# A change to a kernel

A Trainium2 kernel in Tile for eight cores. Each change is traced through the code before it is run; then its result is given, and at the end why.

## The inputs

From the reference program:

~~~python
D_MODEL = 1024
BATCH = 1
SEQ = 256
DEPTH = 1
HEAD_DIM = 128
H_DELTA = D_MODEL // HEAD_DIM
DK_DELTA = HEAD_DIM
DV_DELTA = HEAD_DIM
CONV_WIDTH = 4
CHUNK = 64
H_DIFF = D_MODEL // HEAD_DIM
DH_DIFF = HEAD_DIM // 2
DV_DIFF = HEAD_DIM
Q_BLOCK = 128
N_BUCKETS = 32
MAX_DISTANCE = 128
N_EXPERTS = 32
TOP_K = 4
D_FF = D_MODEL
SWIGLU_LIMIT = 7.0
SWIGLU_ALPHA = 1.702
EXPERT_BLOCK = 256
EPS = 1e-6
W_DELTA_QK = H_DELTA * DK_DELTA
W_DELTA_V = H_DELTA * DV_DELTA
W_DIFF_QK = H_DIFF * 2 * DH_DIFF
W_DIFF_V = H_DIFF * DV_DIFF
CONV_CH = 2 * W_DELTA_QK + W_DELTA_V
IN_SPLITS = (W_DELTA_QK, W_DELTA_QK, W_DELTA_V, W_DELTA_V, H_DELTA, H_DELTA,
             W_DIFF_QK, W_DIFF_QK, W_DIFF_V, D_MODEL, D_MODEL)
D_IN = sum(IN_SPLITS)
kernel_name = 'hybrid_gdn_diffattn_moe_block'
_drawn_inputs = setup_float32
def setup_float32(seed: int = 0) -> dict:
    key = jax.random.key(0)
    ks = jax.random.split(key, 24)
    def nrm(k, shape, scale):
        return scale * jax.random.normal(k, shape, jnp.float32)
    dt = jnp.exp(jax.random.uniform(ks[5], (DEPTH, H_DELTA), jnp.float32, math.log(1e-3), math.log(1e-1)))
    return {
        'x': nrm(ks[0], (BATCH, SEQ, D_MODEL), 1.0),
        'g_mix': 1.0 + nrm(ks[1], (DEPTH, D_MODEL), 0.02),
        'w_in': nrm(ks[2], (DEPTH, D_MODEL, D_IN), D_MODEL ** -0.5),
        'b_gate': nrm(ks[3], (DEPTH, 2, D_MODEL), 0.1),
        'conv_w': nrm(ks[4], (DEPTH, CONV_WIDTH, CONV_CH), CONV_WIDTH ** -0.5),
        'a_log': jnp.log(jax.random.uniform(ks[6], (DEPTH, H_DELTA), jnp.float32, 1.0, 16.0)),
        'dt_bias': dt + jnp.log(-jnp.expm1(-dt)),
        'g_delta_out': 1.0 + nrm(ks[7], (DEPTH, DV_DELTA), 0.02),
        'q_norm': 1.0 + nrm(ks[8], (DEPTH, DH_DIFF), 0.02),
        'k_norm': 1.0 + nrm(ks[9], (DEPTH, DH_DIFF), 0.02),
        'lambda_q1': nrm(ks[10], (DEPTH, DH_DIFF), 0.1),
        'lambda_k1': nrm(ks[11], (DEPTH, DH_DIFF), 0.1),
        'lambda_q2': nrm(ks[12], (DEPTH, DH_DIFF), 0.1),
        'lambda_k2': nrm(ks[13], (DEPTH, DH_DIFF), 0.1),
        'g_subln': 1.0 + nrm(ks[14], (DEPTH, DV_DIFF), 0.02),
        'rel_bias': nrm(ks[15], (N_BUCKETS, H_DIFF), 0.5),
        'w_o': nrm(ks[16], (DEPTH, D_MODEL, D_MODEL), D_MODEL ** -0.5),
        'g_ffn': 1.0 + nrm(ks[17], (DEPTH, D_MODEL), 0.02),
        'w_router': nrm(ks[18], (DEPTH, D_MODEL, N_EXPERTS), D_MODEL ** -0.5),
        'b_router': nrm(ks[19], (DEPTH, N_EXPERTS), 0.01),
        'w_up': nrm(ks[20], (DEPTH, N_EXPERTS, D_MODEL, 2 * D_FF), D_MODEL ** -0.5),
        'b_up': nrm(ks[21], (DEPTH, N_EXPERTS, 2 * D_FF), 0.02),
        'w_down': nrm(ks[22], (DEPTH, N_EXPERTS, D_FF, D_MODEL), D_FF ** -0.5),
        'b_down': nrm(ks[23], (DEPTH, N_EXPERTS, D_MODEL), 0.02),
    }
def setup_float32(seed=0):
    import zlib
    import numpy as np
    out = dict(_drawn_inputs(seed))
    spreads = {}
    factors = {'lambda_q1': 5.385, 'b_up': 5.65, 'b_down': 6.483, 'g_delta_out': 3.145}
    for name, (base, spread) in spreads.items():
        noise = np.random.default_rng([zlib.crc32(name.encode()), seed]).standard_normal(out[name].shape)
        drawn = base * np.exp(spread * noise) if base else spread * noise
        out[name] = __import__('jax').numpy.asarray(drawn.astype(out[name].dtype))
    for name, factor in factors.items():
        out[name] = (out[name] * factor).astype(out[name].dtype)
    return out
def setup_inputs():
    return {k: jnp.asarray(v).astype(jnp.bfloat16) for k, v in setup_float32(0).items()}
~~~

## The kernel

This version passes the check below. Parts that the changes do not touch are left out, as marked.

~~~python
from contextlib import ExitStack
import numpy as np
import ml_dtypes
import concourse.bass as bass
from concourse import mybir
BF = mybir.dt.bfloat16
HF = mybir.dt.float16
F32 = mybir.dt.float32
A = mybir.AluOpType
ACT = mybir.ActivationFunctionType
AX = mybir.AxisListType
ET = mybir.EngineType
EPS = 1e-6
ALL = [list(range(8))]
SEQ = ["m", "d", "m", "m", "b", "f", "d", "m", "b", "f", "d", "m", "f", "d", "m", "m", "r", "f", "f", "f",
 "mqfl", "mqfl", "mqvfgl", "mvqfgl", "mvqfgl", "mvqfg", "mvqfg", "mvqfgg", "mvqfgg", "mvqfgg", "mvqfgg", "mvqfg", "mfg", "mf", "f",
 "mf", "mf", "f", "m"]
CAP = 64
GATE = 23
NWARM = 11
def input_shard_spec():
    a = ("core_a", "core_b", "hbm")
    return {
        "w_up": (None, a, None, None),
        "w_down": (None, a, None, None),
        "b_up": (None, a, None),
        "b_down": (None, a, None),
        "w_o": (None, a, None),
        "a_log": (None, a),
        "dt_bias": (None, a),
        "rel_bias": (None, a),
    }
def _pack(cols):
    off, o = {}, 0
    for k, v in cols.items():
        off[k] = (o, o + v.shape[1])
        o += v.shape[1]
    return np.concatenate([np.asarray(v, np.float32) for v in cols.values()], 1).astype(np.float16), off
def _consts():
    i = np.arange(128)
    j, q = i[:, None], i[None, :]
    keep, mixc = {}, {}
    keep["ones"] = np.ones((128, 128))
    keep["su"] = (j < q).astype(np.float32)
    keep["sel16"] = (j % 16 == np.arange(16)[None, :]).astype(np.float32)
    for t in range(2):
        keep[f"selr{t}"] = (t * 16 + j % 16 == np.arange(32)[None, :]).astype(np.float32)
    keep["iota"] = np.broadcast_to(np.arange(1, CAP + 1)[None, :], (128, CAP))
    mixc["J"] = np.eye(128)[::-1]
    for n, s in enumerate([1, 2, 4, 8]):
        mixc[f"m{n}"] = -((j // (2 * s) == q // (2 * s)) & (j % (2 * s) < s) & (q % (2 * s) >= s)).astype(np.float32)
    mixc["tri"] = (j <= q).astype(np.float32)
    n = np.arange(256)
    nf = np.maximum(n, 1).astype(np.float32)
    large = 16 + (np.log(nf / np.float32(16)) / np.float32(np.log(8.0)) * np.float32(16)).astype(np.int32)
    bucket = np.where(n < 16, n, np.minimum(large, 31))
    oh = np.zeros((32, 384), np.float32)
    for m in range(256):
        oh[bucket[255 - m], m] = 1
    s4 = np.zeros((4, 4, CAP), np.float32)
    for k in range(4):
        s4[k, k, :] = 1
    bf = ml_dtypes.bfloat16
    return _pack(keep), _pack(mixc), oh.astype(bf), s4.reshape(4, 4 * CAP).astype(bf), np.eye(128).astype(np.float16)
def kernel(tc, ins, outs):
    nc = tc.nc
    V, S, T, G, SP = nc.vector, nc.scalar, nc.tensor, nc.gpsimd, nc.sync
    out = outs[0]
    (ck, koff), (cm, moff), coh, cs4, cid = _consts()
    h_k = nc.inline_tensor(ck, name="cst_k")
    h_m = nc.inline_tensor(cm, name="cst_m")
    h_oh = nc.inline_tensor(coh, name="cst_oh")
    h_s4 = nc.inline_tensor(cs4, name="cst_s4")
    h_id = nc.inline_tensor(cid, name="cst_id")
    def dep(a, b):
        tc.add_manual_dep(
            a.ins, b.ins.name,
            mybir.DependencyInfo(mybir.DependencyClass.Sync, mybir.DependencyReason.DATA), reason="order")
    with ExitStack() as st:
        cp = st.enter_context(tc.sbuf_pool(name="cp", bufs=1))
        wp = st.enter_context(tc.sbuf_pool(name="wp", bufs=28))
        cur = [cp]
        ps = st.enter_context(tc.psum_pool(name="ps", bufs=1))
        def sb(shape, dt, name, tag=None, bufs=None):
            return cur[0].tile(shape, dt, name=name, tag=tag or name, bufs=bufs)
        def x4(shape, dt, name):
            return cp.tile(shape, dt, name=name, tag="x4", bufs=2)
        def big(shape, dt, name):
            return wp.tile(shape, dt, name=name, tag="w")
        def bank(shape, dt, name, tag="b", bufs=8):
            return ps.tile(shape, dt, name=name, tag=tag, bufs=bufs)
        CK = sb([128, ck.shape[1]], HF, "CK")
        ident = sb([128, 128], HF, "ident")
        identb = sb([128, 128], BF, "identb")
        xo = sb([32, 1024], BF, "xo")
        bup = sb([128, 2048], BF, "bup")
        bdn = sb([4, 1024], BF, "bdn")
        s4 = sb([128, 4, CAP], BF, "s4")
        rowT = sb([128, 40], F32, "rowT")
        hgf = sb([128, 8, 128], F32, "hgf")
        hgb = hgf[:].rearrange("p a f -> p (a f)").bitcast(BF).rearrange("p (q t f) -> p q t f", q=4, t=2)
        hgw = sb([128, 2, 32], F32, "hgw")
        x2r = sb([128, 256], F32, "x2r")
        hrowf = sb([128, 128], F32, "hrowf")
        hrow = hrowf[:].bitcast(BF)
        wrow = sb([32, 32], F32, "wrow")
        wrg = sb([128, 8, 32], F32, "wrg")
        wr = sb([128, 8, 32], BF, "wr")
        epsT = sb([128, 1], F32, "epsT")
        gfk = sb([128, 8], BF, "gfk")
        ones = sb([128, 128], HF, "ones")
        br = sb([32, 32], BF, "br")
        mst = ExitStack()
        cur[0] = mst.enter_context(tc.sbuf_pool(name="mx", bufs=1))
        def ckc(n):
            a, b = koff[n]
            return CK[:, a:b]
        nm_ = cm.shape[1]
        CM = sb([128, nm_ + 5 * 128], HF, "CM")
        for n, o in (("tri1", 0), ("bd", 1), ("m4", 2), ("m5", 3), ("m6", 4)):
            moff[n] = (nm_ + o * 128, nm_ + o * 128 + 128)
        def cc(n):
            a, b = moff[n]
            return CM[:, a:b]
        def build_masks():
            G.memset(cc("tri1"), 1.0)
            G.memset(CM[:, nm_ + 128:], 0.0)
            for n, w, v in (("bd", 64, 1.0), ("m6", 64, -1.0), ("m5", 32, -1.0), ("m4", 16, -1.0)):
                for p in range(0, 128, 64 if n == "bd" else 2 * w):
                    c = moff[n][0] + p + (0 if n == "bd" else w)
                    G.memset(CM[p:p + w, c:c + w], v)
        triw = CM[:, moff["tri"][0]:moff["tri"][0] + 256]
        x_sb = x4([128, 2, 1024], BF, "x_sb")
        rows = sb([8, 128], BF, "rows")
        for t in range(2):
            SP.dma_start(out=x_sb[:, t, :], in_=ins["x"][0, t * 128:(t + 1) * 128, :])
        S.dma_start(out=ident[:], in_=h_id[:])
        S.dma_start(out=rows[0:8, :], in_=ins["g_mix"].rearrange("o (k c) -> (o k) c", k=8))
        pid = nc.partition_id()
        rowsB = sb([14, 128], BF, "rowsB")
        wib = [big([128, 2, 8, 128], BF, f"wi{i}") for i in range(5)]
        wi = [wib[i // 2][:, i % 2] for i in range(9)]
        offs = [1024, 0, 2048, 5136, 4112, 6160, 3072, 7184, 8208]
        w3 = ins["w_in"][0].rearrange("(k p) c -> p k c", p=128)
        wba = sb([128, 8, 16], BF, "wba")
        cw = ins["conv_w"][0]
        chain = []
        def load_wi(i):
            d = SP.dma_start(out=wi[i], in_=w3[:, :, bass.ds(pid * 128 + offs[i], 128)])
            if len(chain) >= 3:
                dep(d, chain[-3])
            chain.append(d)
        rowsC = sb([12, 128], BF, "rowsC")
        adt = sb([128, 2], BF, "adt")
        lmb = sb([1, 4, 64], BF, "lmb")
        rb = sb([32, 1], BF, "rb")
        oh = sb([32, 384], BF, "oh")
        wo = sb([128, 1024], BF, "wo")
        S.preload_act_table_set("natural_log_exp_and_others")
        load_wi(0)
        for g in (1, 0, 2):
            G.dma_start(out=rowsC[4 * g:4 + 4 * g, :], in_=cw[:, bass.ds(pid * 128 + g * 1024, 128)])
        SP.dma_start(out=wba[:], in_=w3[:, :, 4096:4112])
        G.dma_start(out=adt[:, 0:1], in_=ins["a_log"][:, :].partition_broadcast(128)[:, 0, :])
        G.dma_start(out=adt[:, 1:2], in_=ins["dt_bias"][:, :].partition_broadcast(128)[:, 0, :])
        SP.dma_start(out=CM[:, 0:nm_], in_=h_m[:])
        build_masks()
        G.dma_start(out=rb[:], in_=ins["rel_bias"][:, :])
        load_wi(3)
        G.dma_start(out=oh[:], in_=h_oh[:])
        for i, n in enumerate(["q_norm", "k_norm"]):
            for m in range(2):
                G.dma_start(out=rowsB[8 + i:9 + i, m * 64:(m + 1) * 64], in_=ins[n][:, :])
        V.memset(bup[:], 0.0)
        V.memset(s4[:], 0.0)
        load_wi(4)
        SP.dma_start(out=rowsB[10:12, :], in_=ins["b_gate"][0, :, bass.ds(pid * 128, 128)])
        SP.dma_start(out=rowsB[12:13, :], in_=ins["g_delta_out"][:, :])
        load_wi(1)
        SP.dma_start(out=rowsB[13:14, :], in_=ins["g_subln"][:, :])
        SP.dma_start(out=rowsB[0:8, :], in_=ins["g_ffn"].rearrange("o (k c) -> (o k) c", k=8))
        load_wi(2)
        load_wi(5)
        for i, n in enumerate(["lambda_q1", "lambda_q2", "lambda_k1", "lambda_k2"]):
            (G if i % 2 else SP).dma_start(out=lmb[:, i, :], in_=ins[n][:, :])
        load_wi(6)
        SP.dma_start(out=wr[:], in_=ins["w_router"][0].rearrange("(p k) e -> p k e", k=8))
        load_wi(7)
        for t in range(2):
            SP.dma_start(out=xo[t * 16:(t + 1) * 16, :], in_=ins["x"][0, bass.ds(pid * 16 + t * 128, 16), :])
        load_wi(8)
        SP.dma_start(out=gfk[:], in_=ins["g_ffn"].rearrange("o (p k) -> (o p) k", k=8))
        SP.dma_start(out=CK[:], in_=h_k[:])
        d = SP.dma_start(out=wo[:], in_=ins["w_o"][0])
        dep(d, chain[-3])
        chain.append(d)
        SP.dma_start(out=br[:], in_=ins["b_router"][:, :].partition_broadcast(32)[:, 0, :])
        SP.dma_start(out=bup[0:4, :], in_=ins["b_up"][0])
        SP.dma_start(out=bdn[:], in_=ins["b_down"][0])
        SP.dma_start(out=s4[0:4].rearrange("k a c -> k (a c)"), in_=h_s4[:])
        sh = {}
        wu = [[[None] * 2 for _ in range(4)] for _ in range(4)]
        wd = [[None] * 4 for _ in range(4)]
        def wpiece(shape, name, i):
            if i < 28 or i >= 36:
                return wp.tile(shape, BF, name=name, tag="w")
            return sh["wp2"].tile(shape, BF, name=name, tag="w2")
        def bulk(e, cuts=()):
            n = 12 * e
            src = ins["w_up"][0, e].rearrange("(h k p) c -> h p k c", p=128, k=4)
            for pr in range(2):
                for kh in range(2):
                    for b in range(2):
                        c = pr * 2 + b
                        if n in cuts:
                            yield
                        w = wpiece([128, 4, 512], f"wu{e}_{c}_{kh}", n)
                        n += 1
                        d = SP.dma_start(out=w[:], in_=src[kh][:, :, c * 512:(c + 1) * 512])
                        dep(d, chain[-3])
                        chain.append(d)
                        wu[e][c][kh] = w
            for c in range(4):
                if n in cuts:
                    yield
                w = wpiece([128, 2, 1024], f"wd{e}_{c}", n)
                n += 1
                d = SP.dma_start(out=w[:], in_=ins["w_down"][0, e, c * 256:(c + 1) * 256, :].rearrange("(k p) c -> p k c", p=128))
                dep(d, chain[-3])
                chain.append(d)
                wd[e][c] = w
        def bulk_all(e):
            for _ in bulk(e):
                pass
        bulk_all(0)
        b2 = bulk(1, cuts=(GATE,))
        next(b2)
        onesf = sb([128, 128], F32, "onesf")
        xpad = sb([128, 3, 260], HF, "xpad")
        dg = sb([128, 12, 128], HF, "dg")
        qkg = sb([128, 2], F32, "qkg")
        gs8 = sb([128, 1], F32, "gs8")
        hT = x4([128, 8, 256], HF, "hT")
        ss = sb([128, 2], F32, "ss")
        rs = sb([128, 2], F32, "rs")
        rsd = sb([128, 2, 128], F32, "rsd")
        rsb = sb([128, 256], F32, "rsb")
        jk = sb([128, 1024], BF, "jk", tag="f2", bufs=3)
        idf = sb([128, 128], F32, "idf")
        G1 = sb([128, 256], F32, "G1")
        G2 = sb([128, 256], F32, "G2")
        def f1(name, bufs=5):
            return sb([128, 256], F32, name, tag="f1", bufs=bufs)
        def sig_steps(o, z):
            S.activation(o, z, ACT.Exp, scale=-1.0)
            yield
            S.activation(o, o, ACT.Ln, bias=1.0)
            S.activation(o, o, ACT.Exp, scale=-1.0)
            yield
        def sig(o, z):
            for _ in sig_steps(o, z):
                pass
        def rsq(dst, src, scale):
            S.activation(dst, src, ACT.Ln, bias=epsT[:, 0:1], scale=scale)
            S.activation(dst, dst, ACT.Exp, scale=-0.5)
        def proj(dst, i):
            for k in range(8):
                T.matmul(dst, lhsT=wi[i][:, k, :], rhs=hT[:, k, :], start=(k == 0), stop=(k == 7))
                if k == 3:
                    yield
        def conv(g):
            pc = bank([128, 256], F32, f"pc{g}")
            for j in range(4):
                T.matmul(pc[:], lhsT=dg[:, g * 4 + j, :], rhs=xpad[:, g, j:j + 256], start=(j == 0), stop=(j == 3))
            return pc
        def ev(c, dst, src):
            if c == 0:
                V.tensor_copy(dst, src)
            else:
                S.copy(dst, src)
        def main():
            V.memset(epsT[:], EPS)
            V.memset(onesf[:], 1.0)
            V.memset(xpad[:, :, 0:3], 0.0)
            V.memset(ones[:], 1.0)
            V.tensor_copy(identb[:], ident[:])
            V.tensor_copy(idf[:], ident[:])
            pr = bank([128, 8], BF, "pr")
            T.transpose(out=pr[:], in_=rows[:], identity=identb[0:8, 0:8])
            V.tensor_copy(rowT[:, 0:8], pr[:])
            pT = [bank([128, 2, 256], BF, f"pT{kk}") for kk in range(4)]
            for t in range(2):
                for k in range(8):
                    T.transpose(out=pT[k // 2][:, k % 2, t * 128:(t + 1) * 128], in_=x_sb[:, t, k * 128:(k + 1) * 128], identity=identb[:])
            for t in range(2):
                S.activation(jk[:], x_sb[:, t, :], ACT.Square, accum_out=ss[:, t:t + 1])
            rsq(rs[:], ss[:], 1.0 / 1024)
            for k in range(2):
                V.tensor_scalar(hT[:, k, :], pT[k // 2][:, k % 2, :], rowT[:, k:k + 1], None, A.mult)
            for t in range(2):
                V.tensor_scalar(rsd[:, t, :], idf[:], rs[:, t:t + 1], None, A.mult)
            for k in (2, 3, 4):
                V.tensor_scalar(hT[:, k, :], pT[k // 2][:, k % 2, :], rowT[:, k:k + 1], None, A.mult)
            for k in (5, 6, 7):
                S.activation(hT[:, k, :], pT[k // 2][:, k % 2, :], ACT.Copy, scale=rowT[:, k:k + 1])
            pj = bank([128, 256], F32, "pjk")
            prC = bank([128, 12], BF, "prC")
            prs = bank([128, 256], F32, "prs")
            for k in range(8):
                T.matmul(pj[:], lhsT=wi[0][:, k, :], rhs=hT[:, k, :], start=(k == 0), stop=(k == 7))
                if k == 3:
                    T.transpose(out=prC[:], in_=rowsC[:], identity=identb[0:12, 0:12])
                    V.tensor_copy(rowT[:, 8:20], prC[:])
                    for j in (4, 5, 6, 7):
                        V.tensor_scalar(dg[:, j, :], ident[:], rowT[:, 8 + j:9 + j], None, A.mult)
                    for j in (0, 1, 2, 3, 8, 9, 10, 11):
                        G.tensor_scalar(dg[:, j, :], ident[:], rowT[:, 8 + j:9 + j], None, A.mult)
                if k == 5:
                    T.matmul(prs[:], lhsT=onesf[:], rhs=rsd[:].rearrange("p a b -> p (a b)"), start=True, stop=True)
            S.copy(rsb[:], prs[:])
            V.tensor_tensor(xpad[:, 1, 3:259], pj[:], rsb[:], A.mult)
            yield
            pc = conv(1)
            yield
            zk = f1("zk")
            V.tensor_scalar(zk[:], pc[:], -40.0, None, A.max)
            th = f1("thk")
            sig(th[:], zk[:])
            yield
# ... lines 330 to 346 left out
            E = sh["E"]
            AT = sb([128, 3, 128], HF, "AT")
# ... lines 349 to 365 left out
            for n in range(1, 7):
                IP = [None, None]
# ... lines 368 to 387 left out
            BT = sb([128, 128], HF, "BT")
# ... lines 389 to 422 left out
        def decay():
# ... lines 424 to 461 left out
            E = sb([128, 3, 128], F32, "E")
# ... lines 463 to 471 left out
        def qch():
# ... lines 473 to 501 left out
            QKT = sb([128, 3, 128], HF, "QKT")
# ... lines 503 to 530 left out
        def rowprep():
            prB = bank([128, 14], BF, "prB")
            T.transpose(out=prB[:], in_=rowsB[:], identity=identb[0:14, 0:14])
            V.tensor_copy(rowT[:, 20:34], prB[:])
            V.tensor_scalar(qkg[:, 0:1], rowT[:, 28:29], 0.125, None, A.mult)
            V.tensor_copy(qkg[:, 1:2], rowT[:, 29:30])
            V.tensor_scalar(gs8[:], rowT[:, 33:34], 0.8, None, A.mult)
            yield
        def bias():
            pf = bank([1, 384], F32, "pf")
            T.matmul(pf[:], lhsT=rb[:], rhs=oh[:], start=True, stop=True)
            yield
            fb = sb([1, 384], HF, "fb")
            V.tensor_copy(fb[:], pf[:])
            V.memset(fb[:, 256:384], -60000.0)
            Hk = sb([128, 256], HF, "Hk")
            src = fb[0:1, 0:256]
            src = bass.AP(src.tensor, src.offset, [list(src.ap[0]), [1, 128], [1, 256]])
            G.dma_start(out=Hk[:], in_=src)
            sh["Hk"] = Hk
# ... lines 551 to 612 left out
            at = sb([128, 384], HF, "at")
# ... lines 614 to 666 left out
        def warm():
            while True:
                pw = bank([128, 512], F32, "pw")
                T.matmul(pw[:], lhsT=ident[:], rhs=CM[:, 0:512], start=True, stop=True)
                yield
# ... lines 672 to 675 left out
            def run(seq):
                for c in seq:
                    if c == "m":
                        next(m, None)
                    elif c == "w":
                        next(wm)
                    else:
                        next(ch[c], "end")
# ... lines 684 to 690 left out
        cur[0] = st.enter_context(tc.sbuf_pool(name="moe", bufs=1, reuse_waits="tile"))
# ... lines 692 to 697 left out
            inc = c.remote_dma_broadcast_einops(recv[:], part[:], remote_sem=c.sems[0],
                                                rearrange="R (S p) t f -> S (R p) t f", sizes={"p": 16})
            c.wait_inc(c.sems[0], inc, acquire=[recv[:]])
        with tc.manual_schedule(engines={ET.PE, ET.DVE, ET.Activation}):
            pxt = bank([128, 8, 2, 16], F32, "pxt")
            pxr = bank([128, 256], F32, "pxr")
            for k in range(8):
                T.matmul(pxt[:, k], lhsT=xo[:, k::8], rhs=ident[0:32, 0:32], start=(k == 0), stop=False)
            for q in range(4):
                T.matmul(pxr[q * 32:q * 32 + 32, :], lhsT=ident[0:32, 0:32], rhs=xo[:, q * 256:(q + 1) * 256], start=True, stop=False)
            for k in range(8):
                for t in range(2):
                    T.matmul(pxt[:, k, t, :], lhsT=recv[:, t, k::8], rhs=ckc("sel16"), start=False, stop=(k == 7 and t == 1))
            x2T = sb([128, 8, 32], F32, "x2T")
            pxv = pxt[:].rearrange("p k t q -> p k (t q)")
            V.tensor_copy(x2T[:], pxv)
            sqx = sb([128, 8, 32], BF, "sqx")
            S.activation(sqx[:], pxv, ACT.Square)
            for t in range(2):
                for q in range(4):
                    T.matmul(pxr[q * 32:q * 32 + 32, :], lhsT=ckc(f"selr{t}"), rhs=recv[:, t, q * 256:(q + 1) * 256], start=False, stop=(t == 1))
            pss = bank([128, 2], F32, "pss")
            plg = bank([32, 64], F32, "plg")
            def logits(ks):
                for k in ks:
                    T.matmul(plg[:, 0:32], lhsT=x2T[:, k, :], rhs=wrg[:, k, :], start=(k == 0), stop=(k == 7))
            for k in range(8):
                for q in range(4):
                    T.matmul(pss[q * 32:q * 32 + 32, 0:1], lhsT=sqx[:, k, :], rhs=ones[:, 0:1], start=(k == 0), stop=(k == 7))
            logits(range(8))
            for i in range(NWARM):
                pw = bank([128, 512], F32, f"warm{i}") if i == 0 else pw
                T.matmul(pw[:], lhsT=identb[:], rhs=bup[:, 0:512], start=True, stop=True)
            rr = sb([128, 1], F32, "rr")
            S.activation(rr[:], pss[:, 0:1], ACT.Ln, bias=epsT[:, 0:1], scale=1.0 / 1024)
            S.activation(rr[:], rr[:], ACT.Exp, scale=-0.5)
            S.activation(hrow[:, 0:256], pxr[:], ACT.Copy, scale=rr[:, 0:1])
            lg = sb([32, 32], F32, "lg")
            V.scalar_tensor_tensor(lg[:], plg[:, 0:32], rr[0:32, 0:1], br[:], A.mult, A.add)
            mx8 = sb([32, 8], F32, "mx8")
            V.max(mx8[:], lg[:])
            nm = sb([32, 1], F32, "nm")
            V.tensor_scalar(nm[:], mx8[:, 0:1], -1.0, None, A.mult)
            V.memset(mx8[:, 4:8], 3e38)
            lr = sb([32, 32], F32, "lr")
            V.match_replace(lr[:], mx8[:], lg[:], -3e38)
            ex = sb([32, 32], F32, "ex")
            S.activation(ex[:], lg[:], ACT.Exp, bias=nm[:, 0:1])
            tdum = sb([1, 1], F32, "tdum")
            S.activation(tdum[:], nm[0:1, 0:1], ACT.Tanh)
            esum = sb([32, 1], F32, "esum")
            V.scalar_tensor_tensor(ex[:], lr[:], -2.9e38, ex[:], A.is_lt, A.mult, accum_out=esum[:])
            V.reciprocal(esum[:], esum[:])
            wlast = V.tensor_scalar(wrow[:], ex[:], esum[:, 0:1], None, A.mult)
            V.tensor_copy(x2r[:], pxr[:])
        n0 = len(chain)
        for _ in b2:
            pass
        dep(chain[n0], wlast)
        bulk_all(2)
        if True:
            inc = c.remote_dma_broadcast_einops(hgf[:], hrowf[:], remote_sem=c.sems[1],
                                                repeat="R (a p) f -> S (R p) a f", sizes={"p": 16})
            incw = c.remote_dma_broadcast_einops(hgw[:], wrow[:], remote_sem=c.sems[2],
                                                 repeat="R (t p) f -> S (R p) t f", sizes={"p": 16})
            c.wait_inc(c.sems[1], inc, acquire=[hgf[:]])
            c.wait_inc(c.sems[2], incw, acquire=[hgw[:]])
        blk.close()
        wl = sb([128, 2, 4], F32, "wl")
        mk = sb([128, 2, 4], BF, "mk")
        ppos = bank([128, 3, 4], F32, "ppos")
        posm = sb([128, 2, 4], F32, "posm")
        Pm = sb([128, 2, 4, CAP], BF, "Pm")
        Pw = sb([128, 2, 4, 2, CAP], BF, "Pw")
        xsT = sb([128, 8, 4, CAP], BF, "xsT")
        cnt = sb([1, 5], mybir.dt.int32, "cnt")
        part2 = x4([128, 2, 2, 512], BF, "part2")
        PwT = sb([128, 4, 256], BF, "PwT")
        def combine_weights():
            for t in range(2):
                for e in range(4):
                    V.tensor_scalar(Pw[:, t, e], ckc("iota").unsqueeze(1).to_broadcast([128, 2, CAP]), posm[:, t, e:e + 1],
                                    wl[:, t, e:e + 1], A.is_equal, A.mult)
            pPw = bank([128, 4, 256], BF, "pPw")
            for e in range(4):
                for t in range(2):
                    T.transpose(out=pPw[:, e, t * 128:(t + 1) * 128], in_=Pw[:, t, e, :, :].rearrange("p a b -> p (a b)"), identity=identb[:])
            S.copy(PwT[:], pPw[:])
            wlb = sb([128, 2, 4], BF, "wlb")
            V.tensor_copy(wlb[:], wl[:])
            pwl = bank([4, 256], BF, "pwl")
            for t in range(2):
                T.transpose(out=pwl[:, t * 128:(t + 1) * 128], in_=wlb[:, t, :], identity=identb[:])
            wlT = sb([4, 256], BF, "wlT")
            V.tensor_copy(wlT[:], pwl[:])
            return wlT
        def bias_down(wlT):
            for t in range(2):
                for b in range(2):
                    acc[t][b] = bank([128, 512], F32, f"acc{t}{b}")
                    T.matmul(acc[t][b][:], lhsT=wlT[:, t * 128:(t + 1) * 128], rhs=bdn[:, b * 512:(b + 1) * 512], start=True, stop=False)
        def overflow(e, j, wuo, wdo, bks):
            n = f"{e}{j}"
            po = sb([128, 2], F32, "po" + n, tag="o_po")
            V.tensor_scalar(po[:], posm[:, :, e], -float(CAP * j), None, A.add)
            pm = sb([128, 2, 2, CAP], BF, "pm" + n, tag="o_pm")
            for t in range(2):
                V.tensor_scalar(pm[:, 0, t], ckc("iota"), po[:, t:t + 1], None, A.is_equal)
                V.tensor_scalar(pm[:, 1, t], ckc("iota"), po[:, t:t + 1], wl[:, t, e:e + 1], A.is_equal, A.mult)
            px = bks[0][:].rearrange("p (k c) -> p k c", k=8)
            for k in range(8):
                for t in range(2):
                    T.matmul(px[:, k], lhsT=hgb[:, k // 2, t, (k % 2) * 128:(k % 2) * 128 + 128], rhs=pm[:, 0, t], start=(t == 0), stop=(t == 1))
            xs = sb([128, 8, CAP], BF, "oxs" + n, tag="o_xs")
            V.tensor_tensor(xs[:], px, rowT[:, 20:28].unsqueeze(2).to_broadcast([128, 8, CAP]), A.mult)
            pw = bks[2][0:CAP, 0:256].rearrange("p (t c) -> p t c", t=2)
            for t in range(2):
                T.matmul(pw[:, t, :], lhsT=pm[:, 1, t], rhs=identb[:], start=True, stop=True)
            pwT = sb([CAP, 2, 128], BF, "opwT" + n, tag="o_pwT")
            S.copy(pwT[:], pw)
            acT = sb([128, 8, CAP], BF, "oac" + n, tag="o_acT")
            for c in range(4):
                pu = bks[1][0:CAP, :]
                T.matmul(pu, lhsT=s4[:, e, :], rhs=bup[:, c * 512:(c + 1) * 512], start=True, stop=False)
                for k in range(8):
                    T.matmul(pu, lhsT=xs[:, k, :], rhs=wuo[c * 2 + k // 4][:, k % 4, :], start=False, stop=(k == 7))
                gm = sb([CAP, 256], F32, f"ogm{n}{c}", tag="gm", bufs=2)
                lc = sb([CAP, 256], F32, f"olc{n}{c}", tag="lc", bufs=2)
                tg = sb([CAP, 256], F32, f"otg{n}{c}", tag="tg", bufs=2)
                ac = sb([CAP, 256], BF, f"oac{n}{c}", tag="ac", bufs=2)
                V.tensor_scalar(gm[:], pu[:, 0::2], 7.0, None, A.min)
                S.activation(tg[:], gm[:], ACT.Tanh, scale=0.851)
                V.tensor_scalar(lc[:], pu[:, 1::2], -7.0, 7.0, A.max, A.min)
                V.scalar_tensor_tensor(lc[:], lc[:], 1.0, gm[:], A.add, A.mult)
                V.scalar_tensor_tensor(ac[:], tg[:], 1.0, lc[:], A.add, A.mult)
                pa = bks[2][:, 0:2 * CAP].rearrange("p (i c) -> p i c", i=2)
                for i in range(2):
                    T.matmul(pa[:, i, :], lhsT=ac[:, i * 128:(i + 1) * 128], rhs=identb[0:CAP, 0:CAP], start=True, stop=True)
                S.copy(acT[:, c * 2:c * 2 + 2, :], pa)
            ye = sb([CAP, 1024], BF, "oye" + n, tag="o_ye")
            for b in range(2):
                sl = slice(b * 512, (b + 1) * 512)
                py = bks[b][0:CAP, :]
                for k in range(8):
                    T.matmul(py, lhsT=acT[:, k, :], rhs=wdo[k // 2][:, k % 2, sl], start=(k == 0), stop=(k == 7))
                S.activation(ye[:, sl], py, ACT.Copy, scale=0.5)
                for t in range(2):
                    T.matmul(bks[2][:], lhsT=pwT[:, t, :], rhs=ye[:, sl], start=True, stop=True)
                    of = sb([128, 512], F32, f"of{n}{b}{t}", tag="o_f")
                    S.copy(of[:], bks[2][:])
                    V.tensor_tensor(acc[t][b][:], acc[t][b][:], of[:], A.add)
        def all_overflow():
            engs = (ET.PE, ET.DVE, ET.Activation, ET.SP)
            cntv = nc.values_load(cnt[0:1, 4:5], engines=engs, min_val=0, max_val=256)
            with tc.If(cntv > CAP, preferred_fallthrough_block=False):
                bks = [bank([128, 512], F32, f"obk{i}") for i in range(3)]
                wuo = [wp.tile([128, 4, 512], BF, name=f"wuo{i}", tag="w") for i in range(8)]
                wdo = [wp.tile([128, 2, 1024], BF, name=f"wdo{i}", tag="w") for i in range(4)]
                for e in range(4):
                    ce = nc.values_load(cnt[0:1, e:e + 1], engines=engs, min_val=0, max_val=256)
                    with tc.If(ce > CAP, preferred_fallthrough_block=False):
                        src = ins["w_up"][0, e].rearrange("(h k p) c -> h p k c", p=128, k=4)
                        for c in range(4):
                            for kh in range(2):
                                SP.dma_start(out=wuo[c * 2 + kh][:], in_=src[kh][:, :, c * 512:(c + 1) * 512])
                        for c in range(4):
                            SP.dma_start(out=wdo[c][:], in_=ins["w_down"][0, e, c * 256:(c + 1) * 256, :].rearrange("(k p) c -> p k c", p=128))
                        for j in range(1, 256 // CAP):
                            with tc.If(ce > CAP * j, preferred_fallthrough_block=False):
                                overflow(e, j, wuo, wdo, bks)
        acc = [[None] * 2 for _ in range(2)]
        actT, acs, yes = {}, {}, {}
        pus, pys = {}, {}
        def up_mm(e, pr, ks):
            if ks[0] == 0:
                if pr == 0:
                    actT[e] = sb([128, 4, 128], BF, f"actT{e}", tag="actT", bufs=2)
                pus[e, pr] = bank([128, 512], F32, f"pu{e}{pr}")
                for b in range(2):
                    cb = pr * 2 + b
                    T.matmul(pus[e, pr][b * 64:b * 64 + 64, :], lhsT=s4[:, e, :], rhs=bup[:, cb * 512:(cb + 1) * 512], start=True, stop=False)
            pu = pus[e, pr]
            for k in ks:
                for b in range(2):
                    T.matmul(pu[b * 64:b * 64 + 64, :], lhsT=xsT[:, k, e, :], rhs=wu[e][pr * 2 + b][k // 4][:, k % 4, :],
                             start=False, stop=(k == 7))
        def up_el(e, pr):
            pu = pus[e, pr]
            gm = sb([128, 256], F32, f"gm{e}{pr}", tag="gm", bufs=2)
            lc = sb([128, 256], F32, f"lc{e}{pr}", tag="lc", bufs=2)
            tg = sb([128, 256], F32, f"tg{e}{pr}", tag="tg", bufs=2)
            ac = sb([128, 256], BF, f"ac{e}{pr}", tag="ac", bufs=2)
            V.tensor_scalar(gm[:], pu[:, 0::2], 7.0, None, A.min)
            S.activation(tg[:], gm[:], ACT.Tanh, scale=0.851)
            V.tensor_scalar(lc[:], pu[:, 1::2], -7.0, 7.0, A.max, A.min)
            V.scalar_tensor_tensor(lc[:], lc[:], 1.0, gm[:], A.add, A.mult)
            V.scalar_tensor_tensor(ac[:], tg[:], 1.0, lc[:], A.add, A.mult)
            acs[e, pr] = ac
        def tr(e, pr):
            pat = bank([128, 2, 128], F32, f"paT{e}{pr}")
            for j in range(2):
                for h in range(2):
                    c = j * 128 + h * 64
                    T.matmul(pat[h * 64:h * 64 + 64, j, :], lhsT=acs[e, pr][:, c:c + 64], rhs=identb[:], start=True, stop=True)
            S.copy(actT[e][:, pr * 2:pr * 2 + 2, :], pat[:])
        def down(e, kts):
            if kts[0] == 0:
                pys[e] = bank([128, 512], F32, f"py{e}")
            py = pys[e]
            for kt in kts:
                pr, hh, j = kt // 4, (kt // 2) % 2, kt % 2
                for b in range(2):
                    T.matmul(py[b * 64:b * 64 + 64, :], lhsT=actT[e][:, pr * 2 + j, hh * 64:hh * 64 + 64],
                             rhs=wd[e][kt // 2][:, kt % 2, b * 512:(b + 1) * 512], start=(kt == 0), stop=(kt == 7))
            if kts[-1] == 7:
                ye = sb([128, 512], BF, f"ye{e}", tag="ye", bufs=2)
                S.activation(ye[:], py[:], ACT.Copy, scale=0.5)
                yes[e] = ye
        acc = [[None] * 2 for _ in range(2)]
        def comb(e):
            for t in range(2):
                for b in range(2):
                    T.matmul(acc[t][b][:], lhsT=PwT[b * 64:b * 64 + 64, e, t * 128:(t + 1) * 128], rhs=yes[e][b * 64:b * 64 + 64, :],
                             start=False, stop=(e == 3))
        with tc.manual_schedule(engines={ET.PE, ET.DVE, ET.Activation}):
            lo, hi = range(0, 4), range(4, 8)
            wsl = hgw[:, :, bass.ds(pid * 4, 4)]
            V.tensor_scalar(mk[:], wsl, 0.0, None, A.is_gt)
            T.matmul(ppos[:, 0, :], lhsT=ckc("su"), rhs=mk[:, 0, :], start=True, stop=True)
            T.matmul(ppos[:, 1, :], lhsT=ckc("ones"), rhs=mk[:, 0, :], start=True, stop=False)
            T.matmul(ppos[:, 1, :], lhsT=ckc("su"), rhs=mk[:, 1, :], start=False, stop=True)
            for t in range(2):
                T.matmul(ppos[:, 2, :], lhsT=ckc("ones"), rhs=mk[:, t, :], start=(t == 0), stop=(t == 1))
            V.scalar_tensor_tensor(posm[:], ppos[:, 0:2, :], 1.0, mk[:], A.add, A.mult)
            for t in range(2):
                V.tensor_tensor(Pm[:, t], ckc("iota").unsqueeze(1).to_broadcast([128, 4, CAP]),
                                posm[:, t, :].unsqueeze(2).to_broadcast([128, 4, CAP]), A.is_equal)
            V.tensor_copy(wl[:], wsl)
            V.tensor_copy(cnt[:, 0:4], ppos[0:1, 2, :])
            V.tensor_reduce(cnt[:, 4:5], ppos[0:1, 2, :], AX.X, A.max)
            for k in range(8):
                pgx = bank([128, 4 * CAP], F32, f"pgx{k}")
                for t in range(2):
                    T.matmul(pgx[:], lhsT=hgb[:, k // 2, t, (k % 2) * 128:(k % 2) * 128 + 128], rhs=Pm[:, t], start=(t == 0), stop=(t == 1))
                gk = rowT[:, 20 + k:21 + k]
                if k % 2 == 0:
                    V.tensor_scalar(xsT[:, k], pgx[:], gk, None, A.mult)
                else:
                    S.activation(xsT[:, k], pgx[:], ACT.Copy, scale=gk)
            for e in range(4):
                up_mm(e, 0, lo)
                if e == 0:
                    wlT = combine_weights()
                    bulk_all(3)
                else:
                    tr(e - 1, 1)
                up_mm(e, 0, hi)
                up_el(e, 0)
                if e == 0:
                    bias_down(wlT)
                if e:
                    down(e - 1, hi)
                up_mm(e, 1, lo)
                tr(e, 0)
                if e:
                    comb(e - 1)
                up_mm(e, 1, hi)
                up_el(e, 1)
                down(e, lo)
            tr(3, 1)
            down(3, hi)
            comb(3)
            all_overflow()
        V.tensor_copy(part2[:, 0, 0, :], acc[0][0][:])
        S.copy(part2[:, 0, 1, :], acc[1][0][:])
        V.tensor_copy(part2[:, 1, 0, :], acc[0][1][:])
        S.copy(part2[:, 1, 1, :], acc[1][1][:])
        recv2 = x4([128, 2, 2, 512], BF, "recv2")
        with tc.collective(replica_groups=ALL, shared_outs=[recv2[:]], sems=2) as c:
            for b in range(2):
                inc = c.remote_dma_broadcast_einops(recv2[:, b], part2[:, b], remote_sem=c.sems[b],
                                                    rearrange="R (S p) t f -> S (R p) t f", sizes={"p": 16})
            for b in range(2):
                c.wait_inc(c.sems[b], inc, acquire=[recv2[:, b]])
        orow = sb([128, 256], BF, "orow")
        pr2 = [bank([128, 256], F32, f"pr2{b}") for b in range(2)]
        for b in range(2):
            hs = slice(b * 64, b * 64 + 64)
            for t in range(2):
                for q in range(2 * b, 2 * b + 2):
                    T.matmul(pr2[b][q * 32:q * 32 + 32, :], lhsT=ckc(f"selr{t}"), rhs=recv2[:, b, t, (q % 2) * 256:(q % 2) * 256 + 256],
                             start=(t == 0), stop=(t == 1))
            V.tensor_tensor(orow[hs, :], pr2[b][hs, :], x2r[hs, :], A.add)
        og = x4([128, 2, 4, 256], BF, "og")
        with tc.collective(replica_groups=ALL, shared_outs=[og[:]], sems=2) as c:
            for b in range(2):
                inc = c.remote_dma_broadcast_einops(og[:, b], orow[b * 64:b * 64 + 64, :], remote_sem=c.sems[b],
                                                    repeat="R (a p) f -> S (R p) a f", sizes={"p": 16})
            for b in range(2):
                c.wait_inc(c.sems[b], inc, acquire=[og[:, b]])
        for b in range(2):
            for t in range(2):
                (SP if t == 0 else S).dma_start(out=out[0, t * 128:(t + 1) * 128, b * 512:(b + 1) * 512].rearrange("p (q f) -> p q f", q=2),
                                                in_=og[:, b].rearrange("p (q t) f -> p q t f", q=2)[:, :, t, :])
~~~

## The check

Each version is built for the chip and then run in the instruction-level simulator with its race detector on. The run must end, and the outputs must be finite and agree with the reference within bounds. A version can fail by a data race, a semaphore race, a deadlock, NaN or inf, wrong values, a read of memory that it has not written, or a refusal by the build. The simulator fills memory that was never written with NaN and refuses most reads of bytes that still belong to an earlier tile. Tile gives a tile its slot at its first write; tiles of one tag take their slots in the order in which the code first writes them, while other ready work may be reordered; a deadlock over slots is found when the kernel is built.

## Change 1, to the kernel above

~~~diff
--- before.py
+++ after.py
@@ -136,6 +136,7 @@
             SP.dma_start(out=x_sb[:, t, :], in_=ins["x"][0, t * 128:(t + 1) * 128, :])
         S.dma_start(out=ident[:], in_=h_id[:])
         S.dma_start(out=rows[0:8, :], in_=ins["g_mix"].rearrange("o (k c) -> (o k) c", k=8))
+        SP.dma_start(out=CK[:], in_=h_k[:])
         pid = nc.partition_id()
         rowsB = sb([14, 128], BF, "rowsB")
         wib = [big([128, 2, 8, 128], BF, f"wi{i}") for i in range(5)]
@@ -183,6 +184,10 @@
         load_wi(5)
         for i, n in enumerate(["lambda_q1", "lambda_q2", "lambda_k1", "lambda_k2"]):
             (G if i % 2 else SP).dma_start(out=lmb[:, i, :], in_=ins[n][:, :])
+        SP.dma_start(out=br[:], in_=ins["b_router"][:, :].partition_broadcast(32)[:, 0, :])
+        SP.dma_start(out=bup[0:4, :], in_=ins["b_up"][0])
+        SP.dma_start(out=bdn[:], in_=ins["b_down"][0])
+        SP.dma_start(out=s4[0:4].rearrange("k a c -> k (a c)"), in_=h_s4[:])
         load_wi(6)
         SP.dma_start(out=wr[:], in_=ins["w_router"][0].rearrange("(p k) e -> p k e", k=8))
         load_wi(7)
@@ -190,14 +195,9 @@
             SP.dma_start(out=xo[t * 16:(t + 1) * 16, :], in_=ins["x"][0, bass.ds(pid * 16 + t * 128, 16), :])
         load_wi(8)
         SP.dma_start(out=gfk[:], in_=ins["g_ffn"].rearrange("o (p k) -> (o p) k", k=8))
-        SP.dma_start(out=CK[:], in_=h_k[:])
         d = SP.dma_start(out=wo[:], in_=ins["w_o"][0])
         dep(d, chain[-3])
         chain.append(d)
-        SP.dma_start(out=br[:], in_=ins["b_router"][:, :].partition_broadcast(32)[:, 0, :])
-        SP.dma_start(out=bup[0:4, :], in_=ins["b_up"][0])
-        SP.dma_start(out=bdn[:], in_=ins["b_down"][0])
-        SP.dma_start(out=s4[0:4].rearrange("k a c -> k (a c)"), in_=h_s4[:])
         sh = {}
         wu = [[[None] * 2 for _ in range(4)] for _ in range(4)]
         wd = [[None] * 4 for _ in range(4)]
@@ -945,6 +945,8 @@
                 else:
                     S.activation(xsT[:, k], pgx[:], ACT.Copy, scale=gk)
             for e in range(4):
+                if e == 3:
+                    all_overflow()
                 up_mm(e, 0, lo)
                 if e == 0:
                     wlT = combine_weights()
@@ -967,7 +969,6 @@
             tr(3, 1)
             down(3, hi)
             comb(3)
-            all_overflow()
         V.tensor_copy(part2[:, 0, 0, :], acc[0][0][:])
         S.copy(part2[:, 0, 1, :], acc[1][0][:])
         V.tensor_copy(part2[:, 1, 0, :], acc[0][1][:])
~~~

### Trace

1. The hunks in order.
 - The `CK` load moves to just after `rows`, ahead of `pid` and all `w_in` loads. It touches `CK` (pool `cp`).
 - The loads of `br`, `bup[0:4]`, `bdn` and `s4[0:4]` move from after `wo` to before `load_wi(6)`.
 - The old copies of these five lines go, with no `dep` or `chain` entry among them.
 - `all_overflow()` is called at the top of trip `e == 3`. It touches `bks` (tag "b", 8 banks), `wuo`/`wdo` (tag "w", 28 slots), tags "gm", "lc", "tg", "ac", `acc` and `cnt`.
 - The old call after `comb(3)` goes.

2. Could the early `CK` load meet another owner or an unwritten source? `CK` is its own bufs=1 tile from pool `cp`, and `h_k` is an inline tensor made at the top. Printed readers (`ckc("sel16")`, `ckc("su")`, `ckc("iota")`) come far later and are tracked. Closed by `CK = sb([128, ck.shape[1]], HF, "CK")`.

3. Does a memset now wipe the moved `bup` and `s4` rows? `V.memset(bup[:], 0.0)` and `V.memset(s4[:], 0.0)` are written before `load_wi(4)`; the new loads follow `load_wi(5)`. The write-after-write order is still memset, then DMA, and Tile tracks it. The memsets need nothing from SP, so SP cannot wait in a circle. `bdn` and `br` have no other writer in the printed lines.

4. Are the `chain[-3]` distances altered? The moved loads never append, and `wo` still appends after `load_wi(8)`. The chain is identical.

5. Are 12 slots of tag "w" free at the new call? First writes are `wib` 5, pieces n=0..27, then n=36..47: 45 tiles. Pieces 28..35 use "w2". At the top of e=3, `up_mm(2,0)` and `up_mm(2,1)` have run, so n=24..27 (`wu[2]` of pr 0) are spent. `down(1, hi)` ran in trip 2, so n=12..23 are spent, and n=0..11 went earlier. Live are the 12 tiles of expert 3, leaving 16 for `wuo` 8 and `wdo` 4. Even a strict rotation closes: tiles 45..56 fall on tiles 17..28, which are n=12..23.

6. Could expert 3's loads block SP ahead of the block? `bulk_all(3)` is written in trip 0. Even if its slots all come from expert 0, the last reader there is `down(0, hi)` in trip 1, on PE ahead of the block. No cycle forms.

7. Are there 3 banks for `bks`? Live across the call are `acc` with 4 banks and `py2`, opened by `down(2, lo)` and unfinished: 5. `pu21` was last read by `up_el(2, 1)`, `paT20` by its `S.copy`, and `py1` by `ye1`. 5+3=8 equals bufs=8. A rotation cannot be the rule, because `acc` already stays while many later "b" tiles are given banks in trips 0..3. After the block `tr(2, 1)` takes a bank when `bks` is released, and the release needs nothing later.

8. Does tag "ac" deadlock? `acs[2,1]` is still unread at the call, since `tr(2, 1)` follows it. `acs[2,0]` was consumed by `tr(2, 0)`, so one slot of two is free. Overflow trip c=0 takes it, its `pa` matmuls read it, and c=1 takes it again, then c=2 and c=3. PE issues the `pa` matmuls before the next `pu`, so each release comes before the next need. "gm", "lc", "tg" have no live holder after `up_el(2, 1)`. `o_acT` and `o_ye` are separate from `actT` and `ye`, so `actT[2]` survives.

9. What happens to the open sums? `bias_down` used `start=True, stop=False` on full 128x512 banks. If overflow runs, `V.tensor_tensor(acc[t][b][:], acc[t][b][:], of[:], A.add)` rewrites them, then `comb(2)` and `comb(3)` add with `start=False`. The Trainium skill's PSUM page says vector writes neither set nor clear the written bits, and that a matmul without `first_mm` then adds where the bit is set. The bits were set over the whole bank by `bias_down`, so the seed is kept. The same page allows a synchronised read in mid-group.

10. Does a start flag inside overflow hurt `py2` or `acc`? The page limits the clearing to the bank written, and `bks` occupy other banks. The sum over experts only changes order.

11. Are overflow's inputs ready? `acc` is filled in trip 0; `posm`, `wl`, `cnt`, `hgb`, `s4`, `bup` are all written before the expert loop. `values_load` reads `cnt` after `V.tensor_reduce`, and SP is in `engs`. PE, DVE and Activation work written after a conditional is not new: each nested `tc.If(ce > CAP...)` is already followed by the next expert's.

12. Weighing: no fault is found. The riskiest access is the `bks` claim on the last three banks beside `acc` and `py2`, closed by `bufs=8` and the reads in `up_el(2, 1)`. Next is the add into open `acc`; the bits set in `bias_down` only settle that the later `start=False` matmuls add on. The forecast is a pass, with residual doubt about the exact slot fit inside the conditional.

Verdict before the run: it passes the check (chance of passing: 82 in 100).

### Result

The version deadlocked.

~~~text
concourse.bass_interp.DeadlockException: Deadlock detected!
Tile oac010_1495 (needed by I-1410, BassTileConditionalBlock from kernel.py::852) is waiting for a slot of tag 'ac' of pool 'moe' (bufs=2); only 1 of that tag's slots is held (by ac21_1382), but this control-flow block can't start until as many are free as its body uses.
If the tiles on a line above must be live at the same time, raise bufs= for their tag or give some of them another tag.
Core 0, ins I-3332, InstMatmult from kernel.py::878 deadlocked waiting for instruction I-1410, BassTileConditionalBlock from kernel.py::852 to start in instruction I-3332
Core 0, ins I-3332, InstMatmult from kernel.py::878 deadlocked waiting for instruction I-1483, InstMatmult from kernel.py::821 to start in instruction I-3332
Core 0, ins I-3333, InstMatmult from kernel.py::878 deadlocked waiting for instruction I-1483, InstMatmult from kernel.py::821 to start in instruction I-3333
Core 0, ins I-3333, InstMatmult from kernel.py::878 deadlocked waiting for instruction I-3332, InstMatmult from kernel.py::878 to start in instruction I-3333
Core 0, ins I-3334, InstMatmult from kernel.py::882 deadlocked waiting for instruction I-1483, InstMatmult from kernel.py::821 to start in instruction I-3334
Core 0, ins I-3334, InstMatmult from kernel.py::882 deadlocked waiting for instruction I-3332, InstMatmult from kernel.py::878 to start in instruction I-3334
Core 0, ins I-3334, InstMatmult from kernel.py::882 deadlocked waiting for instruction I-3333, InstMatmult from kernel.py::878 to start in instruction I-3334
Core 0, ins I-3335, InstMatmult from kernel.py::882 deadlocked waiting for instruction I-1483, InstMatmult from kernel.py::821 to start in instruction I-3335
Core 0, ins I-3335, InstMatmult from kernel.py::882 deadlocked waiting for instruction I-3334, InstMatmult from kernel.py::882 to start in instruction I-3335
[cut]
~~~

## Trying a fix

The message says the block of `all_overflow` (I-1410) cannot start: its tile `oac010` needs tag "ac", bufs=2, `ac21` holds one slot, and as many must be free as the body uses. The body makes an "ac" tile per `c`, so it asks for both slots at once; step 8 let one suffice. `ac21` is written in `up_el(2, 1)` and read only by `tr(2, 1)`. The change put the call before that read, and the read stands behind `up_mm(3, 0, lo)`, whose matmuls wait on the block. The message is cut there. The repair here puts the read first. After `up_mm(3, 0, lo)` the block would face `acc` 4, `py2`, `pu30` and `bks` 3, nine banks of 8, so `tr(2, 1)` goes ahead of the call. "gm", "lc" and "tg" have no such reader.

~~~diff
--- before.py
+++ after.py
@@ -947,4 +947,5 @@
             for e in range(4):
                 if e == 3:
+                    tr(2, 1)
                     all_overflow()
                 up_mm(e, 0, lo)
@@ -952,5 +953,5 @@
                     wlT = combine_weights()
                     bulk_all(3)
-                else:
+                elif e < 3:
                     tr(e - 1, 1)
                 up_mm(e, 0, hi)
~~~

With `tr(2, 1)` ahead, `ac21` is released before the block and both "ac" slots come free. `paT21` goes with its `S.copy`, leaving `acc` 4, `py2` 1 and `bks` 3, exactly 8 banks. Tag "w" has 12 live tiles and 12 asked, of 28 slots. No space is added. The remaining risk is another slot count hidden by the first message, or the conditional read and write of the open `acc` sums; a pass is likely. Chance of passing: 85 in 100.

The patched version passed the check.

The pass confirms that reading `ac21` before the block removes the deadlock, and that the other slot counts and the conditional's place amid the open `acc` sums satisfy the check; nothing printed shows whether any expert overflowed in the run, so the adds into `acc` may not have been executed, and the patched version was not run on a chip. The patch cures the fault for the check and keeps the early call. It gives up `up_mm(3, 0, lo)` standing ahead of `tr(2, 1)`. Putting the read first was not the only repair open: the message also names giving some of the tiles another tag.

## Why change 1 failed

The rule comes from the message: a control-flow block starts only when each tag has as many slots free as its body uses for tiles that do not hold one already, however early the body would release them. In the kernel before the change the call came after `comb(3)`, so `tr(3, 1)` had already read the last `ac` tile. Under `tc.manual_schedule` PE keeps the written order, so a `tr` written behind the block cannot pass it.

On a chip. The build stops while the instructions are being ordered, so no program exists and nothing reaches a chip.

The trace in hindsight. Step 8 went wrong. It correctly found `acs[2,1]` unread and "one slot of two is free", then let the body run through c=0..3 on that single slot. It assumed that a conditional claims slots tile by tile at each first write, as straight code does. The code showed the held tile and its reader behind the call; what the block needs at entry comes only from the message.

The live count of step 7 (4 `acc`, `py2`, 3 `bks`) stands at eight, and the patched version keeps it once `paT21` is released. Its remark that `tr(2, 1)` takes a bank after the block holds only if the block can start. Step 5's rotation figures are a side argument; its live count of 12 `w` tiles suffices. Step 11 set aside the block's effect on later engine work without testing its entry condition.

To carry over. When a control-flow block stands between a tile's write and its last read, count for each tag shared with the body the slots that such tiles hold, and require as many free as the body uses for tiles that do not hold one already (here `bks`, not `acc`), not merely enough to run it tile by tile.
